# A change to a kernel

A Trainium2 kernel in Tile. Each change is traced through the code before it is run; then its result is given, and at the end why.

## The inputs

From the reference program:

~~~python
D_MODEL = 1024
BATCH = 1
SEQ = 512
DEPTH = 2
N_META = 16
CHUNK = 128
PAD_FRONT = (-N_META) % CHUNK
RET_HEADS = 4
RET_QK_DIM = D_MODEL // 8
RET_V_DIM = 2 * RET_QK_DIM
RET_QK_W = RET_HEADS * RET_QK_DIM
RET_V_W = RET_HEADS * RET_V_DIM
CONV_CH = D_MODEL
CONV_WIDTH = 31
MIX_IN_EVEN = 2 * RET_QK_W + 2 * RET_V_W + 2 * CONV_CH
MIX_OUT_EVEN = RET_V_W + CONV_CH
RET_DECAY_OFFSET = 5.0
ROPE_BASE = 10000.0
SB_HEADS = 16
SB_HEAD_DIM = D_MODEL // SB_HEADS
D_FF = 4 * D_MODEL
EPS = 1e-6
N_EVEN = (DEPTH + 1) // 2
N_ODD = DEPTH // 2
kernel_name = "hybrid_retention_conformer_stickbreaking_trunk"
_first_inputs = setup_inputs
_drawn_inputs = setup_inputs
def setup_inputs(seed: int = 0) -> dict:
    key = jax.random.key(seed)
    ks = jax.random.split(key, 17)
    nrm = lambda kk, shape, s: jax.random.normal(kk, shape, jnp.float32) * s
    return {
        "x": nrm(ks[0], (BATCH, SEQ, D_MODEL), 1.0),
        "meta": nrm(ks[1], (N_META, D_MODEL), 1.0),
        "norm_mix_g": 1.0 + nrm(ks[2], (DEPTH, D_MODEL), 0.02),
        "norm_mlp_g": 1.0 + nrm(ks[3], (DEPTH, D_MODEL), 0.02),
        "even_w_in": nrm(ks[4], (N_EVEN, D_MODEL, MIX_IN_EVEN), D_MODEL ** -0.5),
        "even_ret_gn_g": 1.0 + nrm(ks[5], (N_EVEN, RET_HEADS, RET_V_DIM), 0.02),
        "even_conv_w": nrm(ks[6], (N_EVEN, CONV_WIDTH, CONV_CH), CONV_WIDTH ** -0.5),
        "even_conv_b": nrm(ks[7], (N_EVEN, CONV_CH), 0.01),
        "even_conv_ln_g": 1.0 + nrm(ks[8], (N_EVEN, CONV_CH), 0.02),
        "even_conv_ln_b": nrm(ks[9], (N_EVEN, CONV_CH), 0.01),
        "even_w_out": nrm(ks[10], (N_EVEN, MIX_OUT_EVEN, D_MODEL), MIX_OUT_EVEN ** -0.5),
        "odd_w_qkv": nrm(ks[11], (N_ODD, D_MODEL, 3 * D_MODEL), D_MODEL ** -0.5),
        "odd_q_norm_g": 1.0 + nrm(ks[12], (N_ODD, SB_HEAD_DIM), 0.02),
        "odd_k_norm_g": 1.0 + nrm(ks[13], (N_ODD, SB_HEAD_DIM), 0.02),
        "odd_w_o": nrm(ks[14], (N_ODD, D_MODEL, D_MODEL), D_MODEL ** -0.5),
        "mlp_w1": nrm(ks[15], (DEPTH, D_MODEL, D_FF), D_MODEL ** -0.5),
        "mlp_w2": nrm(ks[16], (DEPTH, D_FF, D_MODEL), D_FF ** -0.5),
    }
def setup_inputs(seed=0):
    import zlib
    import numpy as np
    out = dict(_first_inputs(seed))
    spreads = {}
    factors = {'norm_mlp_g': 2.674,
     'even_ret_gn_g': 6.556,
     'even_conv_b': 6.871,
     'even_conv_ln_g': 5.792,
     'even_conv_ln_b': 8.0,
     'odd_q_norm_g': 8.0,
     'odd_k_norm_g': 8.0}
    for name, (base, spread) in spreads.items():
        noise = np.random.default_rng([zlib.crc32(name.encode()), seed]).standard_normal(out[name].shape)
        drawn = base * np.exp(spread * noise) if base else spread * noise
        out[name] = __import__('jax').numpy.asarray(drawn.astype(out[name].dtype))
    for name, factor in factors.items():
        out[name] = (out[name] * factor).astype(out[name].dtype)
    return out
def setup_inputs(seed=0):
    import zlib
    import numpy as np
    out = dict(_drawn_inputs(seed))
    spreads = {}
    factors = {'even_ret_gn_g': 32.522,
     'even_conv_ln_g': 33.714,
     'even_conv_ln_b': 47.635,
     'odd_q_norm_g': 200.0,
     'odd_k_norm_g': 200.0,
     'norm_mlp_g': 2.932,
     'odd_w_qkv': 4.457,
     'odd_w_o': 4.507}
    for name, (base, spread) in spreads.items():
        noise = np.random.default_rng([zlib.crc32(name.encode()), seed]).standard_normal(out[name].shape)
        drawn = base * np.exp(spread * noise) if base else spread * noise
        out[name] = __import__('jax').numpy.asarray(drawn.astype(out[name].dtype))
    for name, factor in factors.items():
        out[name] = (out[name] * factor).astype(out[name].dtype)
    return out
~~~

## The kernel

This version passes the check below. Parts that the changes do not touch are left out, as marked.

~~~python
import math
from contextlib import ExitStack
import numpy as np
import concourse.bass as bass
import concourse.tile as tile
from concourse import mybir
from concourse._compat import with_exitstack
F32 = mybir.dt.float32
F32R = mybir.dt.float32r
BF16 = mybir.dt.bfloat16
AF = mybir.ActivationFunctionType
ALU = mybir.AluOpType
PSUM = bass.MemoryType.PSUM
P = 128
SEQ = 512
NMETA = 16
T = SEQ + NMETA
HT = T // 2
D = 1024
# ... lines 20 to 25 stand in the diff
PC_NORM = 0
PC_QN = PC_NORM + 4 * NK
PC_KN = PC_QN + 1
PC_CONVW = PC_KN + 1
PC_CONVB = PC_CONVW + NK * TAPS
PC_LNG = PC_CONVB + NK
PC_LNB = PC_LNG + NK
PC_GN = PC_LNB + NK
NPC = PC_GN + NK
CC_ID = 0
CC_ONE = CC_ID + P
CC_BLK = CC_ONE + P
CC_CAUS = CC_BLK + P
CC_COS = CC_CAUS + P
CC_SIN = CC_COS + T
CC_MASK = CC_SIN + T
CC_KDEC = CC_MASK + RH * P
CC_S = CC_KDEC + RH
CC_S2 = CC_S + RH
NCC = CC_S2 + RH
RET_LOGG = [math.log1p(-(2.0 ** (-5.0 - h))) for h in range(RH)]
RET_GC = [math.exp(P * lg) for lg in RET_LOGG]
DBG = None
KA = 6
def unit_order():
    units = []
    for j in range(NK):
        units += [("w_in", 0, 4096 + j * P), ("w_in", 0, 3072 + j * P)]
    for h in range(RH + 1):
        if h < RH:
            units += [("w_in", 0, 512 + h * P), ("w_in", 0, h * P)]
            units += [("w_in", 0, 1024 + h * 256 + e * P) for e in range(2)]
        if h > 0:
            units += [("w_in", 0, 2048 + (h - 1) * 256 + e * P) for e in range(2)]
    for part in range(2):
        units += [("w_out", part * D, m * P) for m in range(NK)]
    units += mlp_units(0)
    for p in range(8):
        units += [("w_qkv", 0, 2 * D + p * P), ("w_qkv", 0, D + p * P), ("w_qkv", 0, p * P)]
# ... lines 65 to 67 left out
    return units
MLP_STEPS = [(1, 0), (1, 1), (2, 0), (1, 2), (2, 1), (1, 3), (2, 2), (2, 3)]
def mlp_units(layer):
    units = []
    for which, c in MLP_STEPS:
        for m in range(NK):
            if which == 1:
                units.append((f"w1_{layer}", 0, c * D + m * P))
            else:
                units.append((f"w2_{layer}", c * D, m * P))
    return units
@with_exitstack
def trunk(ctx, tc, xT, wts, par, con, out):
    nc = tc.nc
    pool = lambda name, **kw: ctx.enter_context(tc.tile_pool(name=name, **kw))
    cp = pool("const", bufs=1)
    wp = pool("wts", bufs=2)
    sp = pool("small", bufs=2)
# ... lines 86 to 137 stand in the diff
    def new_set(pl, tag, name):
        return [
            (pl.tile([P, T], F32R, tag=f"{tag}h{k}", name=f"{name}h{k}"),
             pl.tile([P, T], F32R, tag=f"{tag}l{k}", name=f"{name}l{k}"))
            for k in range(NK)
        ]
    def split(dst, src, n):
        nc.scalar.copy(dst[0][:, :n], src)
        nc.vector.tensor_tensor(dst[1][:, :n], src, dst[0][:, :n].bitcast(F32), ALU.subtract)
    def split_g(dst, src, g, n):
        nc.scalar.activation(dst[0][:, :n], src, AF.Copy, scale=g)
        nc.vector.scalar_tensor_tensor(
            dst[1][:, :n], src, g, dst[0][:, :n].bitcast(F32), ALU.mult, ALU.subtract)
    class Sum:
        def __init__(self, name, n):
            self.acc, self.name, self.n, self.i = None, name, n, 0
        def add(self, src):
            if self.acc is None:
                self.acc = src
                return
            new = sp.tile([P, T], F32, tag="sum", name=f"{self.name}s{self.i}")
            self.i += 1
            nc.gpsimd.tensor_tensor(new[:, :self.n], self.acc, src, ALU.add)
            self.acc = new[:, :self.n]
        def total(self, dst, scale, bias=0.0):
# ... lines 163 to 246 stand in the diff
        r = mp2.tile([P, T], F32, tag=name[0] + "r", name=f"{name}r")
        nc.scalar.copy(two(xs[0:64, :]), ps[64:128])
        nc.scalar.copy(two(xs[64:128, :]), ps[0:64])
# ... lines 250 to 257 stand in the diff
        for e in range(2):
            pv = gemm("w_in", setA, T)
# ... lines 260 to 382 stand in the diff
                if which == 1:
                    hid[c] = new_set(*(mine if c % 2 == 0 else (pl, "C")), f"hid{layer}{c}")
                    for m in range(NK):
                        ps = gemm(f"w1_{layer}", x, n)
                        r = pt2.tile([P, T], F32, tag="r", name=f"r{layer}{c}{m}")[:, :n]
                        q = pt2.tile([P, T], F32, tag="q", name=f"q{layer}{c}{m}")[:, :n]
                        nc.vector.scalar_tensor_tensor(v2(r, n), ps, 0.0, v2(rb[:, :n], n), ALU.max, ALU.mult)
                        dh, dl = hid[c][m]
                        nc.scalar.activation(dh[:, :n], r, AF.Square)
                        nc.scalar.activation(q, r, AF.Square)
                        nc.vector.tensor_tensor(dl[:, :n], q, dh[:, :n].bitcast(F32), ALU.subtract)
                elif c < 3:
                    residual(f"w2_{layer}", hid[c], n)
                else:
                    res = after(hid[c])
        return res
    setE = None
    def after0(x):
        nonlocal setE
        setE = new_set(act, "B", "x2")
        return residual("w2_0", x, T, 1, setE, "n2")
    s = mlp(0, setD, s, T, (actA, "A"), after0)
    if DBG:
        DBG("h_l0", h)
    rb, e2 = rstd(s, "n2", True)
# ... lines 408 to 418 stand in the diff
    blk = ca[:, CC_BLK:CC_BLK + P]
    caus = ap1.tile([P, P], BF16, name="caus")
    nc.vector.tensor_copy(caus, ca[:, CC_CAUS:CC_CAUS + P])
    idb = ap1.tile([P, P], BF16, name="idb")
    nc.vector.tensor_copy(idb, ident)
    Eb = [ap1.tile([P, T - P * q], F32, name=f"E{q}") for q in range(NQ)]
    for q in range(NQ):
        nc.gpsimd.memset(Eb[q][:, 0:1], 1.0)
    Wm = [ap1.tile([P, NQ, 2, MW], F32, name=f"Wm{b}") for b in range(2)]
    vT = ap1.tile([P, T + MW], F32, name="vT")
    nc.gpsimd.memset(vT[:, T:], 0.0)
    KQ = [256, 256, 384, 512]
    wTh = [ap1.tile([P, KQ[k]], F32R, name=f"wTh{k}") for k in range(4)]
    wTl = [ap1.tile([P, KQ[k]], F32R, name=f"wTl{k}") for k in range(4)]
    mTh = ap1.tile([P, SEQ], F32R, name="mTh")
    mTl = ap1.tile([P, SEQ], F32R, name="mTl")
    vm = [ap1.tile([P, 2, 2, 64], F32R, name=f"vm{b}") for b in range(2)]
    for t in (wTh[0][:, P:], wTl[0][:, P:], mTh, mTl, vm[0], vm[1]):
# ... lines 437 to 439 left out
    oT = [ap1.tile([P, SEQ], F32, name=f"oT{p}") for p in range(8)]
    def gemm_parts(what, x, n, ks=range(NK), w=None):
        hi, lo, at = w or (*weights(what), 0)
        state["part"] = state.get("part", 0) + 1
        width = HT if n == T else SEQ
        parts = []
        for hf in range(n // width):
            ps = pqk.tile([P, 512], F32, tag="qk", name=f"qk{state['part']}_{hf}")
            parts.append((slice(hf * width, hf * width + width), ps[:, :width]))
        for i, k in enumerate(ks):
            xh, xl = x[k]
            for t, (a, b) in enumerate(((hi, xh), (hi, xl), (lo, xh))):
                for sl, ps in parts:
                    nc.tensor.matmul(ps, a[:, at + i, :], b[:, sl], start=(i == 0 and t == 0), stop=(i == len(ks) - 1 and t == 2))
        return parts
    def bank(name, tag="at", bufs=None):
        return pat.tile([P, 512], F32, tag=tag, name=name, bufs=bufs)
    pe = bank("pe2", "qs", 1)
    for q in range(NQ):
        nc.tensor.matmul(pe[:, q:q + 1], s.acc[:, q * P:(q + 1) * P], ones[:, 0:1], start=True, stop=True)
    e2t = ap1.tile([P, NQ, 2], F32, name="e2t")
    for a in range(2):
        nc.vector.tensor_scalar(e2t[:, :, a], pe[:, :NQ], EPS / D, EPS * EPS, ALU.mult, ALU.add)
    def queries(p):
        (_, ps), = gemm_parts("w_qkv", setE, SEQ)
        raw = sp.tile([P, T], F32, tag="sum", name=f"qraw{p}")[:, :SEQ]
# ... lines 466 to 472 left out
        sq = sp.tile([P, T], F32, tag="sq", name=f"qsq{p}")[:, :SEQ]
        nc.scalar.activation(sq, pq, AF.Square)
        xv = ap2.tile([P, NQ, 2], F32, tag="qxv", name=f"qxv{p}")
# ... lines 476 to 483 left out
        ys = ap2.tile([P, 2, NQ, 2], F32, tag="qs", name=f"qs{p}")
# ... lines 485 to 487 left out
    def keys(p):
        raw = sp.tile([P, T], F32, tag="sum", name=f"kraw{p}")
        xv = ap1.tile([P, T], F32, tag="hxv", name=f"kxv{p}")
        sq = sp.tile([P, T], F32, tag="sq", name=f"ksq{p}")
        parts = gemm_parts("w_qkv", setE, T)
        for sl, ps in parts:
            nc.scalar.copy(raw[:, sl], ps)
        nc.gpsimd.tensor_tensor(sq, raw, raw, ALU.mult)
        for sl, ps in parts:
# ... lines 497 to 506 left out
    def pair_qkv(p):
        for sl, ps in gemm_parts("w_qkv", setE, T):
# ... lines 509 to 511 left out
        pk = bank(f"pv{p}", "qs", 1)
# ... lines 513 to 520 left out
        for a in range(2):
            r = slice(32 * a, 32 * a + NMETA)
            src = pm[r, a * 64:(a + 1) * 64]
# ... lines 524 to 526 left out
        q, ys = queries(p)
        Q2, K2 = [], []
        for a in range(2):
# ... lines 530 to 532 left out
            for hf in range(2):
                dst = slice(64 * hf, 64 * hf + 64)
# ... lines 535 to 539 left out
    def weights_of(p, a, Q2, K2, ys, wm):
        Ws = []
        for q in range(NQ):
# ... lines 543 to 547 left out
            sg = ap2.tile([P, n], F32, tag=f"sp{q}", name=f"sp{p}{a}{q}", bufs=1)
            if q == 0:
                parts = [(0, HT, 0), (HT, HT, 0)]
            else:
                w = max(n, 256)
                parts = [(T - w, w, w - n)]
            off = 0
            for i, (k0, w, skip) in enumerate(parts):
# ... lines 556 to 563 left out
                nc.scalar.activation(sg[:, off:off + m], pz[:, skip:w], AF.Sigmoid, scale=ys[:, 1, q, a:a + 1])
                off += m
            nc.vector.tensor_tensor_scan(E[:, 1:n], kp[:, :n - 1], zero.to_broadcast([P, n - 1]), 1.0, ALU.mult, ALU.add)
            nc.vector.tensor_tensor(W, sg[:, :nx], E[:, :nx], ALU.mult)
            nc.gpsimd.tensor_tensor(wm[:, q, a, :NMETA], sg[:, nx:n], E[:, nx:n], ALU.mult)
            Ws.append(W)
        return Ws
    def values_of(p, a, Ws, vs):
        for kb in (3, 2, 1, 0):
            nq = (kb + 1) * P
            px = bank(f"pw{p}{a}{kb}")
            for q in range(kb + 1):
                nc.tensor.transpose(px[:, q * P:(q + 1) * P], Ws[q][:, (kb - q) * P:(kb - q + 1) * P], ident)
            nc.scalar.copy(wTh[kb][:, :nq], px[:, :nq])
            nc.vector.tensor_tensor(wTl[kb][:, :nq], px[:, :nq], wTh[kb][:, :nq].bitcast(F32), ALU.subtract)
        po = bank(f"po{p}{a}")
        for kb in (3, 2, 1, 0):
            for t, wt in enumerate((wTh, wTl)):
                nc.tensor.matmul(po[:, :KQ[kb]], vs[:, kb, a], wt[kb],
                                 start=(kb == 3 and t == 0), stop=False)
        return po
    def pair(p, Q2, K2, ys, vs, vmt):
        wm = Wm[p % 2]
        po = []
        for a in range(2):
            Ws = weights_of(p, a, Q2, K2, ys, wm)
            po.append(values_of(p, a, Ws, vs))
        pm = bank(f"pmt{p}")
        for q in range(NQ):
            nc.tensor.transpose(pm[:2 * MW, q * P:(q + 1) * P], wm[:, q], ident)
        nc.scalar.copy(mTh[:2 * MW], pm[:2 * MW])
        nc.vector.tensor_tensor(mTl[:2 * MW], pm[:2 * MW], mTh[:2 * MW].bitcast(F32), ALU.subtract)
        for a in range(2):
            for t, wt in enumerate((mTh, mTl)):
                nc.tensor.matmul(po[a], vmt[:, a], wt, start=False, stop=(t == 1))
            me, other = slice(64 * a, 64 * a + 64), slice(64 * (1 - a), 64 * (1 - a) + 64)
            tmp = ap2.tile([P, SEQ], F32, tag="otmp", name=f"otmp{p}{a}", bufs=1)
            nc.scalar.copy(tmp[me], po[a][other])
            nc.vector.tensor_tensor(oT[p][me], po[a][me], tmp[me], ALU.add)
    for p in range(8):
        pair(p, *pair_qkv(p))
    setO = new_set(act, "B", "oS")
    for p in range(8):
        split(setO[p], oT[p], SEQ)
    for m in range(NK):
        (_, ps), = gemm_parts("w_oa", setO, SEQ, range(KA))
# ... lines 610 to 616 stand in the diff
    for m in range(NK):
        if m % (NK // kb) == 0:
            w = weights("w_ob")
        (_, ps), = gemm_parts("w_ob", setO, SEQ, range(KA, NK), (*w, m % (NK // kb) * kb))
        nc.vector.tensor_tensor(h[m][:, :SEQ], ps, h[m][:, :SEQ], ALU.add)
# ... lines 622 to 628 stand in the diff
            nc.vector.tensor_tensor(h[m][:, :SEQ], ps, h[m][:, :SEQ], ALU.add)
            nc.sync.dma_start(out[m], h[m][:, :SEQ])
    mlp(1, setF, s, SEQ, (act, "B"), after1)
    poolA.close()
    psum.close()
    assert state["unit"] == len(order)
def constants():
    f = np.float32
    c = np.zeros((P, NCC), f)
    half = 64
    inv = (f(10000.0) ** (-np.arange(half, dtype=f) / f(half))).astype(f)
    pos = (639 - np.arange(T)).astype(f)
    ang = (inv[:, None] * pos[None, :]).astype(f).astype(np.float64)
    c[:, CC_COS:CC_COS + T] = np.concatenate([np.cos(ang), np.cos(ang)])
    c[:, CC_SIN:CC_SIN + T] = np.concatenate([-np.sin(ang), np.sin(ang)])
    i = np.arange(P, dtype=np.float64)
    for hd, lg in enumerate(RET_LOGG):
        m = np.where(i[:, None] >= i[None, :], np.exp(lg * i)[:, None], 0.0) * P ** -0.5
# ... lines 647 to 655 left out
def layout(x, meta, norm_mix_g, norm_mlp_g, even_w_in, even_ret_gn_g, even_conv_w, even_conv_b,
# ... lines 657 to 660 left out
    xT = np.ascontiguousarray(tok.T.reshape(NK, P, T))
    mats = {"w_in": a(even_w_in)[0], "w_out": a(even_w_out)[0], "w_qkv": a(odd_w_qkv)[0], "w_o": a(odd_w_o)[0]}
    for layer in range(2):
        mats[f"w1_{layer}"] = a(mlp_w1)[layer]
        mats[f"w2_{layer}"] = a(mlp_w2)[layer]
    order = unit_order()
    wts = np.empty((len(order), P, NK, P), np.float32)
    for u, (name, r, c) in enumerate(order):
        if name == "w_ob":
            kb = NK - KA
            m = mats["w_o"][r:, c:c + D // kb].reshape(kb, P, NK // kb, P)
            wts[u] = m.transpose(1, 2, 0, 3).reshape(P, NK, P)
        else:
            wts[u] = mats["w_o" if name == "w_oa" else name][r:r + D, c:c + P].reshape(NK, P, P).transpose(1, 0, 2)
    cols = lambda v: a(v).reshape(-1, NK, P).transpose(2, 0, 1).reshape(P, -1)
    par = np.concatenate([
# ... lines 677 to 698 left out
~~~

## The check

Each version is built for the chip and then run in the instruction-level simulator with its race detector on. The run must end, and the outputs must be finite and agree with the reference within bounds. A version can fail by a data race, a semaphore race, a deadlock, NaN or inf, wrong values, a read of memory that it has not written, or a refusal by the build. The simulator fills memory that was never written with NaN and refuses most reads of bytes that still belong to an earlier tile. Tile gives a tile its slot at its first write; tiles of one tag take their slots in the order in which the code first writes them, while other ready work may be reordered; a deadlock over slots is found when the kernel is built.

## Change 1, to the kernel above

~~~diff
--- before.py
+++ after.py
@@ -20,6 +20,11 @@
 NK = D // P
 DFF = 4 * D
 TAPS = 31
+TAS = [2,3,3,4,4,5,5,5]
+TAP = .68
+WAIT = 2
+LW = (3,3)
+CAP = 2
 EPS = 1e-6
 RH = 4
 SBH = 16
@@ -86,52 +91,99 @@
     act = pool("act", bufs=1)
     def psums():
         st = ExitStack()
-        return (st, st.enter_context(tc.tile_pool(name="pmm", bufs=2, space=PSUM)),
-                st.enter_context(tc.tile_pool(name="pax", bufs=3, space=PSUM)),
-                st.enter_context(tc.tile_pool(name="pst", bufs=1, space=PSUM)))
-    psum, pmm, pax, pst = psums()
+        return (st, st.enter_context(tc.tile_pool(name="pmm", bufs=2, space=PSUM, reuse_waits="tile")),
+                st.enter_context(tc.tile_pool(name="pax", bufs=4, space=PSUM, reuse_waits="tile")))
+    psum, pmm, pax = psums()
+    pt = cp.tile([P, PC_CONVW], F32, name="pt")
     ca = cp.tile([P, CC_COS], F32, name="ca")
-    nc.scalar.dma_start(ca, con[:, :CC_COS])
-    pt = cp.tile([P, PC_CONVW], F32, name="pt")
-    nc.scalar.dma_start(pt, par[:, :PC_CONVW])
     ident = ca[:, CC_ID:CC_ID + P]
     ones = ca[:, CC_ONE:CC_ONE + P]
     col = lambda c: pt[:, c:c + 1]
     mcol = lambda c: ptm[:, c - PC_CONVW:c - PC_CONVW + 1]
     h = [act.tile([P, T], F32, name=f"h{m}") for m in range(NK)]
-    for m in range(NK):
-        nc.sync.dma_start(h[m], xT[m])
     state = {"unit": 0}
     order = unit_order()
-    WB = 3
-    def weights(what):
+    raws, ready = [], []
+    def load():
+        u = len(raws)
+        raws.append(wp.tile([P, NK, P], F32, tag="raw", name=f"raw{u}", bufs=2))
+        nc.sync.dma_start(raws[u], wts[u])
+    def prepare():
         u = state["unit"]
-        assert order[u][0] == what, (order[u], what)
+        if u == len(order):
+            return
         state["unit"] = u + 1
-        raw = wp.tile([P, NK, P], F32, tag="raw", name=f"raw{u}", bufs=3)
-        nc.sync.dma_start(raw, wts[u])
-        hi = wp.tile([P, NK, P], F32R, tag="whi", name=f"whi{u}", bufs=2)
-        lo = wp.tile([P, NK, P], F32R, tag="wlo", name=f"wlo{u}", bufs=2)
-        nc.scalar.copy(hi, raw)
-        eng = nc.gpsimd if u < 34 else nc.vector
-        eng.tensor_tensor(lo, raw, hi.bitcast(F32), ALU.subtract)
+        if u == len(raws):
+            load()
+        hi = wp.tile([P, NK, P], F32R, tag="whi", name=f"whi{u}", bufs=3)
+        lo = wp.tile([P, NK, P], F32R, tag="wlo", name=f"wlo{u}", bufs=3)
+        nc.scalar.copy(hi, raws[u])
+        eng = nc.gpsimd if 3 <= u < 48 else nc.vector
+        eng.tensor_tensor(lo, raws[u], hi.bitcast(F32), ALU.subtract)
+        if eng is nc.vector:
+            between.spent(1.1)
+        ready.append((order[u][0], hi, lo))
+    def weights(what, ahead=True):
+        name, hi, lo = ready.pop(0)
+        assert name == what, (name, what)
+        if ahead:
+            prepare()
         return hi, lo
     def two(ap):
         return ap.rearrange("p (a b) -> p a b", a=2)
-    def gemm(what, x, n, ks=range(NK)):
-        hi, lo = weights(what)
+    class Between:
+        def __init__(self):
+            self.chains, self.fill, self.left, self.put_off = [], None, 0.0, []
+        def later(self, us, op, *args):
+            self.put_off.append((us, op, args))
+        def step(self, us=1.36):
+            self.left += us
+            late, self.put_off = self.put_off, []
+            for chain in list(self.chains):
+                took = next(chain, self)
+                if took is self:
+                    self.chains.remove(chain)
+                elif took:
+                    self.left += took[0] - took[1]
+            for took, op, args in late:
+                op(*args)
+                self.left -= took
+            self.left = min(self.left, CAP)
+            while self.fill and self.left > 0:
+                took = next(self.fill, None)
+                if took is None:
+                    break
+                self.left -= took
+        def spent(self, us):
+            self.left -= us
+        def chain_up(self):
+            while self.chains or self.put_off:
+                self.chains = [c for c in self.chains if next(c, self) is not self]
+                late, self.put_off = self.put_off, []
+                for _, op, args in late:
+                    op(*args)
+        def finish(self):
+            self.chain_up()
+            for _ in self.fill:
+                pass
+            self.fill = None
+    between = Between()
+    def products(ps, w, k, x, first, last):
+        hi, lo = w
+        for t, (a, b) in enumerate(((hi, x[0]), (hi, x[1]), (lo, x[0]))):
+            for sl, p in ps:
+                nc.tensor.matmul(p, a[:, k, :], b[:, sl], start=(first and t == 0), stop=(last and t == 2))
+    def gemm(what, x, n, at=NK):
+        w = weights(what)
         ps = pmm.tile([P, 2, 512], F32, tag="mm", name=f"mm{state['unit']}")
-        halves = [(0, HT), (1, HT)] if n == T else [(0, SEQ)]
-        w = HT if n == T else SEQ
-        last = len(ks) - 1
-        for i, k in enumerate(ks):
-            xh, xl = x[k]
-            for t, (a, b) in enumerate(((hi, xh), (hi, xl), (lo, xh))):
-                for hf, _ in halves:
-                    nc.tensor.matmul(
-                        ps[:, hf, :w], a[:, k, :], b[:, hf * w:hf * w + w],
-                        start=(i == 0 and t == 0), stop=(i == last and t == 2),
-                    )
+        width = HT if n == T else SEQ
+        halves = [(slice(i * width, i * width + width), ps[:, i, :width]) for i in range(n // width)]
+        for k in range(NK):
+            if k == at:
+                between.chain_up()
+            products(halves, w, k, x[k], k == 0, k == NK - 1)
+            if k % 2:
+                between.step()
         return ps[:, :, :HT] if n == T else ps[:, 0, :SEQ]
     def v2(ap, n):
         return two(ap) if n == T else ap
@@ -163,84 +215,213 @@
             w = HT if self.n == T else SEQ
             for hf in range(self.n // w):
                 sl = slice(hf * w, hf * w + w)
-                ps = pst.tile([P, 512], F32, tag="st", name=f"{self.name}ps{hf}")[:, :w]
+                ps = pax.tile([P, 512], F32, tag="ax", name=f"{self.name}ps{hf}")[:, :w]
                 nc.tensor.matmul(ps, ones, self.acc[:, sl], start=True, stop=True)
                 nc.vector.tensor_scalar(dst[:, sl], ps, scale, bias, ALU.mult, ALU.add)
     def square(src, n, name):
         sq = sp.tile([P, T], F32, tag="sq", name=name)
-        nc.scalar.square(sq[:, :n], src) if hasattr(nc.scalar, "square") else nc.scalar.activation(sq[:, :n], src, AF.Square)
+        nc.scalar.activation(sq[:, :n], src, AF.Square)
         return sq[:, :n]
+    def rsqrt_table(y, t, xv):
+        nc.scalar.activation(y, xv, AF.Abs_reciprocal_sqrt)
+        nc.scalar.activation(t, y, AF.Square)
+    def rsqrt_newton(y, t, xv):
+        nc.vector.scalar_tensor_tensor(t, t, -0.5, xv, ALU.mult, ALU.mult)
+        nc.vector.scalar_tensor_tensor(y, t, 1.5, y, ALU.add, ALU.mult)
     def rsqrt(dst, xv, shape, name, pl=None, tag="rs"):
         full = [P, shape[1]] if shape[1] < SEQ else [P, T]
-        y0 = dst
         t = (pl or sp).tile(full, F32, tag=f"{tag}t", name=f"{name}t", bufs=1)[:, :shape[1]]
-        nc.scalar.activation(y0, xv, AF.Abs_reciprocal_sqrt)
-        nc.scalar.activation(t, y0, AF.Square)
-        nc.vector.scalar_tensor_tensor(t, t, -0.5, xv, ALU.mult, ALU.mult)
-        nc.vector.scalar_tensor_tensor(dst, t, 1.5, y0, ALU.add, ALU.mult)
-    def rstd(sums, name, scaled=False, pl=None):
+        rsqrt_table(dst, t, xv)
+        rsqrt_newton(dst, t, xv)
+    def rstd(sums, name, scaled=False, pl=None, tag="rb"):
         n = sums.n
         xv = sp.tile([P, T], F32, tag="xv", name=f"{name}xv", bufs=1)
         sums.total(xv, 1.0 / D, EPS)
-        rb = (pl or sp).tile([P, T], F32, tag="rb", name=f"{name}rb", bufs=1)
+        rb = (pl or sp).tile([P, T], F32, tag=tag, name=f"{name}rb", bufs=1)
         rsqrt(rb[:, :n], xv[:, :n], [P, n], name)
         if scaled:
             nc.vector.tensor_scalar(xv[:, :n], xv[:, :n], EPS, None, ALU.mult)
             return rb, xv
         return rb
+    def residual(what, x, n, norm=None, xset=None, name="", keep=True):
+        s = Sum(name, n) if norm is not None else None
+        for m in range(NK):
+            ps = gemm(what, x, n)
+            nc.vector.tensor_tensor(v2(h[m][:, :n], n), ps, v2(h[m][:, :n], n), ALU.add)
+            if norm is not None:
+                split_g(xset[m], h[m][:, :n], col(PC_NORM + norm * NK + m), n)
+                s.add(square(h[m][:, :n], n, f"{name}q{m}"))
+        return s
     poolA = ExitStack()
-    actA = poolA.enter_context(tc.tile_pool(name="actA", bufs=1))
+    actA = poolA.enter_context(tc.tile_pool(name="actA", bufs=1, reuse_waits="tile"))
     mix = ExitStack()
-    mp = mix.enter_context(tc.tile_pool(name="mix", bufs=1))
-    mp2 = mix.enter_context(tc.tile_pool(name="mix2", bufs=2))
+    mp = mix.enter_context(tc.tile_pool(name="mix", bufs=1, reuse_waits="tile"))
+    mp2 = mix.enter_context(tc.tile_pool(name="mix2", bufs=2, reuse_waits="tile"))
     ctm = mp.tile([P, NCC - CC_COS], F32, name="ctm")
-    nc.scalar.dma_start(ctm, con[:, CC_COS:])
     ptm = mp.tile([P, NPC - PC_CONVW], F32, name="ptm")
-    nc.scalar.dma_start(ptm, par[:, PC_CONVW:])
     ct = lambda c, n=1: ctm[:, c - CC_COS:c - CC_COS + n]
+    HW = T + TAPS - 1
+    hdn = [mp.tile([P, HW], F32, name=f"hdn{j}") for j in range(NK)]
     setA = new_set(actA, "A", "xn")
+    setB = new_set(act, "B", "og")
+    engines = {nc.tensor.engine, nc.vector.engine, nc.scalar.engine, nc.gpsimd.engine}
+    manual = ExitStack()
+    manual.enter_context(tc.manual_schedule(engines=engines))
+    warm = cp.tile([P, 1], F32, name="warm")
+    nc.vector.memset(warm, 1.0)
+    nc.scalar.activation(warm, warm, AF.Abs_reciprocal_sqrt)
+    for j in range(NK):
+        nc.gpsimd.memset(hdn[j][:, T:], 0.0)
+    nc.sync.dma_start(pt, par[:, :PC_CONVW])
+    load()
+    for m in range(NK):
+        nc.sync.dma_start(h[m], xT[m])
+        if m == 0:
+            load()
+    nc.sync.dma_start(ca, con[:, :CC_COS])
+    load()
+    nc.sync.dma_start(ptm, par[:, PC_CONVW:])
+    nc.sync.dma_start(ctm, con[:, CC_COS:])
+    prepare()
     s = Sum("n0", T)
+    ws, ps01 = [], []
     for m in range(NK):
         split_g(setA[m], h[m], col(PC_NORM + m), T)
-        s.add(square(h[m], T, f"n0q{m}"))
+        if m == 0:
+            prepare()
+            for i in range(2):
+                ws.append(weights("w_in", False))
+                ps = pmm.tile([P, 2, 512], F32, tag="mm", name=f"mm0_{i}")
+                ps01.append((ps, [(slice(f * HT, f * HT + HT), ps[:, f, :HT]) for f in range(2)]))
+        if m % 2:
+            sq = mp2.tile([P, T], F32, tag="kr", name=f"n0q{m}")
+            nc.vector.tensor_tensor(sq, h[m], h[m], ALU.mult)
+        else:
+            sq = mp2.tile([P, T], F32, tag="qr", name=f"n0q{m}")
+            nc.scalar.activation(sq, h[m], AF.Square)
+        s.add(sq)
+        for w, (_, halves) in zip(ws, ps01):
+            products(halves, w, m, setA[m], m == 0, m == NK - 1)
+    prepare()
+    prepare()
     rb0 = rstd(s, "n0")
-    HW = T + TAPS - 1
-    hdn = [mp.tile([P, HW], F32, name=f"hdn{j}") for j in range(NK)]
+    ysum = Sum("ys", T)
+    gated_in = []
     def conv(j):
-        acc = [mp2.tile([P, T], F32, tag=f"acc{e}", name=f"acc{j}_{e}", bufs=1) for e in range(2)]
+        x = hdn[j]
         tap = lambda s: mcol(PC_CONVW + j * TAPS + TAPS - 1 - s)
-        nc.vector.tensor_scalar(acc[0], hdn[j][:, 0:T], tap(0), mcol(PC_CONVB + j), ALU.mult, ALU.add)
-        nc.vector.tensor_scalar(acc[1], hdn[j][:, 1:1 + T], tap(1), None, ALU.mult)
-        for s in range(2, TAPS):
+        acc = [mp2.tile([P, T], F32, tag=f"acc{e}", name=f"acc{j}_{e}", bufs=1) for e in range(3)]
+        TA = TAS[j]
+        side = list(range(TA))
+        for s in range(TA, TAPS):
             a = acc[s % 2]
-            nc.vector.scalar_tensor_tensor(a, hdn[j][:, s:s + T], tap(s), a, ALU.mult, ALU.add)
-        nc.vector.tensor_tensor(hdn[j][:, :T], acc[0], acc[1], ALU.add)
-        ysum.add(hdn[j][:, :T])
-    ysum = Sum("ys", T)
-    BIG = 20000
-    def background(f, *a):
-        keep = tc.cur_priority
-        tc.cur_priority = state.setdefault("bg", keep + BIG)
-        f(*a)
-        state["bg"] = tc.cur_priority
-        tc.cur_priority = keep
-    def normed(ps, name):
-        t = mp2.tile([P, T], F32, tag="xnf", name=name)
-        nc.vector.tensor_tensor(two(t), ps, two(rb0), ALU.mult)
+            if s < TA + 2:
+                nc.vector.tensor_scalar(a, x[:, s:s + T], tap(s), None, ALU.mult)
+            else:
+                nc.vector.scalar_tensor_tensor(a, x[:, s:s + T], tap(s), a, ALU.mult, ALU.add)
+            yield TAP
+            if side and (s - TA) % 5 == 1:
+                e = side.pop(0)
+                if e == 0:
+                    nc.scalar.activation(acc[2], x[:, 0:T], AF.Identity, scale=tap(0), bias=mcol(PC_CONVB + j))
+                    continue
+                t = mp2.tile([P, T], F32, tag="ctap", name=f"ctap{j}_{e}", bufs=1)
+                nc.scalar.activation(t, x[:, e:e + T], AF.Copy, scale=tap(e))
+                nc.gpsimd.tensor_tensor(acc[2], acc[2], t, ALU.add)
+        nc.vector.tensor_tensor(x[:, :T], acc[0], acc[1], ALU.add)
+        nc.gpsimd.tensor_tensor(x[:, :T], x[:, :T], acc[2], ALU.add)
+        ysum.add(x[:, :T])
+        yield TAP
+    def wait(n):
+        for _ in range(n):
+            yield
+    free = []
+    def conv_all():
+        for j in range(NK):
+            while len(gated_in) <= j:
+                yield None
+            yield from conv(j)
+        yield from wait(LW[0])
+        mu = mp2.tile([P, T], F32, tag="ctap", name="mu", bufs=1)
+        ysum.total(mu, 1.0 / D)
+        yield 0.8
+        s = Sum("ln", T)
+        for j in range(NK):
+            y = hdn[j][:, :T]
+            nc.vector.tensor_tensor(y, y, mu, ALU.subtract)
+            s.add(square(y, T, f"lnq{j}"))
+            yield 0.65
+            if j % 2:
+                yield None
+        yield from wait(LW[1])
+        xv = sp.tile([P, T], F32, tag="xv", name="lnxv", bufs=1)
+        s.total(xv, 1.0 / D, EPS)
+        yield 0.8
+        yield None
+        rl = mp2.tile([P, T], F32, tag="acc2", name="lnrb", bufs=1)
+        t = sp.tile([P, T], F32, tag="rst", name="lnt", bufs=1)
+        rsqrt_table(rl, t, xv)
+        yield from wait(2)
+        rsqrt_newton(rl, t, xv)
+        yield 1.4
+        while not free:
+            yield None
+        sets = new_set(actA, "A", "cv")
+        free.append(sets)
+        sg = {}
+        for j in range(NK + 3):
+            if j >= 3:
+                hi, lo = sets[j - 3]
+                nc.vector.tensor_tensor(lo, hdn[j - 3][:, :T], hi.bitcast(F32), ALU.subtract)
+                yield 0.65
+            if 2 <= j < NK + 2:
+                y = hdn[j - 2][:, :T]
+                nc.vector.tensor_tensor(y, y, sg.pop(j - 2), ALU.mult)
+                nc.scalar.copy(sets[j - 2][0], y)
+                yield 0.65
+            if j < NK:
+                y = hdn[j][:, :T]
+                sg[j] = mp2.tile([P, T], F32, tag=("acc0", "acc1", "sg")[j % 3], name=f"lsg{j}", bufs=1 + j % 3 // 2)
+                nc.vector.tensor_tensor(y, y, rl, ALU.mult)
+                nc.scalar.activation(sg[j], y, AF.Sigmoid, scale=mcol(PC_LNG + j), bias=mcol(PC_LNB + j))
+                nc.gpsimd.tensor_scalar(y, y, mcol(PC_LNG + j), mcol(PC_LNB + j), ALU.mult, ALU.add)
+                yield 0.65
+            yield None
+    def normed(parts, name):
+        t = mp2.tile([P, T], F32, tag="xnf", name=name, bufs=1)
+        for sl, ps in parts:
+            v = (lambda x: two(x)) if sl.stop - sl.start == T else (lambda x: x)
+            nc.vector.tensor_tensor(v(t[:, sl]), ps, v(rb0[:, sl]), ALU.mult)
+        between.spent(0.65)
         return t
-    for j in range(NK):
-        nc.gpsimd.memset(hdn[j][:, T:], 0.0)
-        t = normed(gemm("w_in", setA, T), f"gt{j}")
+    whole = lambda ps: [(slice(0, T), ps)]
+    def gate(j, parts):
+        t = normed(parts, f"gt{j}")
         sg = mp2.tile([P, T], F32, tag="sg", name=f"sg{j}")
         nc.scalar.activation(sg, t, AF.Sigmoid)
         nc.gpsimd.tensor_tensor(sg, sg, rb0, ALU.mult)
-        pa = gemm("w_in", setA, T)
-        nc.vector.tensor_tensor(two(hdn[j][:, :T]), pa, two(sg), ALU.mult)
-        background(conv, j)
-    setB = new_set(act, "B", "og")
+        return sg
+    def value(j, ps, sg):
+        nc.vector.tensor_tensor(two(hdn[j][:, :T]), ps, two(sg), ALU.mult)
+        gated_in.append(j)
+        between.spent(0.65)
+    w = weights("w_in", False)
+    halves = [(slice(f * HT, f * HT + HT), pax.tile([P, 512], F32, tag="ax", name=f"mm2_{f}")[:, :HT]) for f in range(2)]
+    for k in range(NK):
+        products(halves, w, k, setA[k], k == 0, k == NK - 1)
+    v2d = lambda i: ps01[i][0][:, :, :HT]
+    value(0, v2d(1), gate(0, whole(v2d(0))))
+    prepare()
+    sg = gate(1, halves)
+    between.fill = conv_all()
+    value(1, gemm("w_in", setA, T), sg)
     cos, sin = ct(CC_COS, T), ct(CC_SIN, T)
-    for t in (cos, sin):
-        nc.gpsimd.tensor_tensor(t, t, rb0, ALU.mult)
+    for j in range(2, NK):
+        sg = gate(j, whole(gemm("w_in", setA, T)))
+        value(j, gemm("w_in", setA, T), sg)
+        if j in (2, 3):
+            t = (cos, sin)[j - 2]
+            nc.gpsimd.tensor_tensor(t, t, rb0, ALU.mult)
     CH = [(512, 16), (384, P), (256, P), (128, P), (0, P)]
     def rotary(ps, name):
         xs = mp2.tile([P, T], F32, tag="rox", name=f"{name}x")
@@ -250,8 +431,9 @@
         nc.vector.tensor_tensor(two(r), ps, two(cos), ALU.mult)
         nc.gpsimd.tensor_tensor(xs, xs, sin, ALU.mult)
         nc.gpsimd.tensor_tensor(r, r, xs, ALU.add)
+        between.spent(0.65)
         return r
-    def projected(hd):
+    def head(hd):
         kr = rotary(gemm("w_in", setA, T), f"k{hd}")
         qr = rotary(gemm("w_in", setA, T), f"q{hd}")
         vt = []
@@ -260,123 +442,122 @@
             v = mp2.tile([P, T], F32, tag=f"vT{e}", name=f"vT{hd}_{e}", bufs=1)
             nc.vector.tensor_tensor(two(v), pv, two(rb0), ALU.mult)
             vt.append(v)
-        return kr, qr, vt
+            between.spent(0.65)
+        between.chains.append(retention(hd, kr, qr, vt))
+    held = {}
     def retention(hd, kr, qr, vt):
+        yield from wait(2)
         kdec = ct(CC_KDEC + hd)
         mask = ct(CC_MASK + hd * P, P)
         mv = mp2.tile([P, 5, 2], F32, tag="mv", name=f"mv{hd}", bufs=2)
         nc.gpsimd.memset(mv, 1.0)
         os_ = []
-        Pst = None
-        for c, (c0, n) in enumerate(CH):
-            cs = slice(c0, c0 + n)
-            pv = pax.tile([P, 512], F32, tag="ax", name=f"pv{hd}_{c}")
-            for e in range(2):
-                nc.tensor.transpose(pv[:n, e * P:(e + 1) * P], vt[e][:, cs], ident)
-            nc.tensor.transpose(pv[:n, 2 * P:3 * P], kr[:, cs], ident)
-            vk = mp2.tile([P, 2 * P], F32, tag="vk", name=f"vk{hd}_{c}")
-            nc.scalar.copy(vk[:n], pv[:n, :2 * P])
-            kt = mp2.tile([P, P], F32, tag="kt", name=f"kt{hd}_{c}")
-            nc.scalar.activation(kt[:n], pv[:n, 2 * P:3 * P], AF.Copy, scale=kdec[:n])
-            po = pax.tile([P, 512], F32, tag="ax", name=f"po{hd}_{c}")
-            nc.tensor.matmul(po[:n, 256:256 + n], kr[:, cs], qr[:, cs], start=True, stop=True)
-            st = mp2.tile([P, P], F32, tag="st", name=f"st{hd}_{c}")
-            nc.vector.tensor_tensor(st[:n, :n], po[:n, 256:256 + n], mask[:n, :n], ALU.mult)
-            nc.tensor.matmul(po[:n, :256], st[:n, :n], vk[:n], start=True, stop=Pst is None)
-            if Pst is not None:
-                nc.tensor.matmul(po[:n, :256], qr[:, cs], Pst, start=False, stop=True)
-            bs = mp2.tile([P, 6], F32, tag="bs", name=f"bs{hd}_{c}")
-            nc.vector.bn_stats(bs[:n], po[:n, :256])
-            nc.vector.bn_aggr(mv[:n, c, :], bs[:n])
-            o = mp2.tile([P, 256], F32, tag=f"o{c}", name=f"o{hd}_{c}", bufs=1)
-            nc.scalar.copy(o[:n], po[:n, :256])
-            os_.append(o)
-            if c < 4:
-                pk = pax.tile([P, 512], F32, tag="ax", name=f"pk{hd}_{c}")
-                nc.tensor.matmul(pk[:, :256], kt[:n], vk[:n], start=True, stop=True)
-                new = mp2.tile([P, 256], F32, tag="P", name=f"P{hd}_{c}")
-                if Pst is None:
-                    nc.vector.tensor_copy(new, pk[:, :256])
-                else:
-                    nc.vector.scalar_tensor_tensor(new, Pst, RET_GC[hd], pk[:, :256], ALU.mult, ALU.add)
-                Pst = new
-        return mv, os_
-    def gated(hd, mv, os_):
-        gs = []
-        for e in range(2):
-            t = normed(gemm("w_in", setA, T), f"rgt{hd}_{e}")
-            sg = mp2.tile([P, T], F32, tag="sg", name=f"rsg{hd}_{e}")
-            nc.scalar.activation(sg, t, AF.Sigmoid)
-            g = mp2.tile([P, T], F32, tag=f"gs{e}", name=f"gs{hd}_{e}", bufs=1)
-            nc.vector.scalar_tensor_tensor(g, t, mcol(PC_GN + 2 * hd + e), sg, ALU.mult, ALU.mult)
-            gs.append(g)
+        Pst = old = None
+        for c in range(len(CH) + 1):
+            if c < len(CH):
+                c0, n = CH[c]
+                cs = slice(c0, c0 + n)
+                pv = pax.tile([P, 512], F32, tag="ax", name=f"pv{hd}_{c}")
+                nc.tensor.matmul(pv[:n, 384:384 + n], kr[:, cs], qr[:, cs], start=True, stop=True)
+                for e in range(2):
+                    nc.tensor.transpose(pv[:n, e * P:(e + 1) * P], vt[e][:, cs], ident)
+                nc.tensor.transpose(pv[:n, 2 * P:3 * P], kr[:, cs], ident)
+                st = mp2.tile([P, P], F32, tag="st", name=f"st{hd}_{c}")
+                nc.vector.tensor_tensor(st[:n, :n], pv[:n, 384:384 + n], mask[:n, :n], ALU.mult)
+                vk = mp2.tile([P, 2 * P], F32, tag="vk", name=f"vk{hd}_{c}")
+                nc.scalar.copy(vk[:n], pv[:n, :2 * P])
+                kt = mp2.tile([P, P], F32, tag="kt", name=f"kt{hd}_{c}")
+                nc.scalar.activation(kt[:n], pv[:n, 2 * P:3 * P], AF.Copy, scale=kdec[:n])
+                new = cs, n, st, vk, kt
+            if old:
+                cs, n, st, vk, kt = old
+                b = c - 1
+                po = pax.tile([P, 512], F32, tag="ax", name=f"po{hd}_{b}")
+                nc.tensor.matmul(po[:n, :256], st[:n, :n], vk[:n], start=True, stop=Pst is None)
+                if Pst is not None:
+                    nc.tensor.matmul(po[:n, :256], qr[:, cs], Pst, start=False, stop=True)
+                if b < 4:
+                    nc.tensor.matmul(po[:, 256:], kt[:n], vk[:n], start=True, stop=True)
+                    st_ = mp2.tile([P, 256], F32, tag="P", name=f"P{hd}_{b}")
+                    if Pst is None:
+                        nc.vector.tensor_copy(st_, po[:, 256:])
+                    else:
+                        nc.vector.scalar_tensor_tensor(st_, Pst, RET_GC[hd], po[:, 256:], ALU.mult, ALU.add)
+                    Pst = st_
+                bs = mp2.tile([P, 6], F32, tag="bs", name=f"bs{hd}_{b}")
+                nc.vector.bn_stats(bs[:n], po[:n, :256])
+                nc.vector.bn_aggr(mv[:n, b, :], bs[:n])
+                o = mp2.tile([P, 256], F32, tag=f"o{b}", name=f"o{hd}_{b}")
+                nc.scalar.copy(o[:n], po[:n, :256])
+                os_.append(o)
+            old = new
+            yield 1.7, 1.2
+            yield from wait(WAIT - 1)
         sc = ct(CC_S + hd)
         sc2 = ct(CC_S2 + hd)
         xv = mp2.tile([P, 5], F32, tag="gxv", name=f"gxv{hd}")
         nc.vector.tensor_scalar(xv, mv[:, :, 1], sc2, EPS, ALU.mult, ALU.add)
         rs = mp2.tile([P, 5], F32, tag="grs", name=f"grs{hd}")
-        rsqrt(rs, xv, [P, 5], f"gn{hd}", mp2, "gn")
+        t = mp2.tile([P, 5], F32, tag="gnt", name=f"gnt{hd}")
+        rsqrt_table(rs, t, xv)
+        yield 0, 0.1
+        yield None
+        rsqrt_newton(rs, t, xv)
         nc.vector.tensor_scalar(rs, rs, sc, None, ALU.mult)
         for c, (c0, n) in enumerate(CH):
             nc.vector.tensor_scalar(os_[c][:n], os_[c][:n], mv[:n, c, 0:1], rs[:n, c:c + 1], ALU.subtract, ALU.mult)
+        yield 0, 2.2
+        yield None
+        held[hd] = os_
+    def gating(hd):
         for e in range(2):
-            es = slice(e * P, (e + 1) * P)
-            pt_ = pax.tile([P, 512], F32, tag="ax", name=f"pt{hd}_{e}")
-            px_ = pax.tile([P, 512], F32, tag="ax", name=f"px{hd}_{e}")
-            for c, (c0, n) in enumerate(CH):
-                d = px_[:, :NMETA] if c == 0 else pt_[:, c0:c0 + P]
-                nc.tensor.transpose(d, os_[c][:n, es], ident[:n, :n])
-            og = mp2.tile([P, T], F32, tag="xnf", name=f"og{hd}_{e}")
-            nc.vector.tensor_tensor(og[:, :SEQ], pt_, gs[e][:, :SEQ], ALU.mult)
-            nc.vector.tensor_tensor(og[:, SEQ:], px_[:, :NMETA], gs[e][:, SEQ:], ALU.mult)
-            split(setB[2 * hd + e], og, T)
-    def conv_norm():
-        mu = mp2.tile([P, T], F32, tag="mu", name="mu", bufs=1)
-        ysum.total(mu, 1.0 / D)
-        s = Sum("ln", T)
-        for j in range(NK):
-            y = hdn[j][:, :T]
-            nc.vector.tensor_tensor(y, y, mu, ALU.subtract)
-            s.add(square(y, T, f"lnq{j}"))
-        return rstd(s, "ln", pl=mp2)
-    held = None
-    for hd in range(RH + 1):
-        kqv = projected(hd) if hd < RH else None
-        if hd == RH - 1:
-            rl = conv_norm()
-        if held:
-            gated(hd - 1, *held)
-        held = retention(hd, *kqv) if kqv else None
+            t = normed(whole(gemm("w_in", setA, T)), f"rgt{hd}_{e}")
+            sg = mp2.tile([P, T], F32, tag="sg", name=f"rsg{hd}_{e}")
+            nc.scalar.activation(sg, t, AF.Sigmoid)
+            g = mp2.tile([P, T], F32, tag="gs", name=f"gs{hd}_{e}")
+            between.later(0.7, nc.vector.scalar_tensor_tensor, g, t, mcol(PC_GN + 2 * hd + e), sg, ALU.mult, ALU.mult)
+            between.chains.append(gated(hd, e, g))
+    def gated(hd, e, g):
+        yield None
+        while hd not in held:
+            yield None
+        es = slice(e * P, (e + 1) * P)
+        px_ = pax.tile([P, 512], F32, tag="ax", name=f"px{hd}_{e}")
+        pt_ = pax.tile([P, 512], F32, tag="ax", name=f"pt{hd}_{e}")
+        for c, (c0, n) in enumerate(CH):
+            d = px_[:, :NMETA] if c == 0 else pt_[:, c0:c0 + P]
+            nc.tensor.transpose(d, held[hd][c][:n, es], ident[:n, :n])
+        nc.vector.tensor_tensor(g[:, :SEQ], pt_, g[:, :SEQ], ALU.mult)
+        nc.vector.tensor_tensor(g[:, SEQ:], px_[:, :NMETA], g[:, SEQ:], ALU.mult)
+        hi, lo = setB[2 * hd + e]
+        nc.scalar.copy(hi, g)
+        between.later(0.65, nc.vector.tensor_tensor, lo, g, hi.bitcast(F32), ALU.subtract)
+        yield 0.6, 0.8
+    head(0)
+    head(1)
+    gating(0)
+    head(2)
+    gating(1)
+    head(3)
+    gating(2)
+    gating(3)
+    free.append(True)
+    def plus(m, ps):
+        nc.vector.tensor_tensor(two(h[m]), ps, two(h[m]), ALU.add)
+        between.spent(0.65)
     for m in range(NK):
-        ps = gemm("w_out", setB, T)
-        nc.vector.tensor_tensor(two(h[m]), ps, two(h[m]), ALU.add)
-    setC = new_set(actA, "A", "cv")
-    for j in range(NK):
-        y = hdn[j][:, :T]
-        sg = mp2.tile([P, T], F32, tag="sg", name=f"lsg{j}")
-        tt = mp2.tile([P, T], F32, tag="xnf", name=f"ltt{j}")
-        nc.vector.tensor_tensor(y, y, rl, ALU.mult)
-        nc.scalar.activation(sg, y, AF.Sigmoid, scale=mcol(PC_LNG + j), bias=mcol(PC_LNB + j))
-        nc.gpsimd.tensor_scalar(tt, y, mcol(PC_LNG + j), mcol(PC_LNB + j), ALU.mult, ALU.add)
-        nc.vector.tensor_tensor(tt, tt, sg, ALU.mult)
-        split(setC[j], tt, T)
-    def residual(what, x, n, norm=None, xset=None, name="", keep=True):
-        s = Sum(name, n) if norm is not None else None
-        for m in range(NK):
-            ps = gemm(what, x, n)
-            nc.vector.tensor_tensor(v2(h[m][:, :n], n), ps, v2(h[m][:, :n], n), ALU.add)
-            if norm is not None:
-                split_g(xset[m], h[m][:, :n], col(PC_NORM + norm * NK + m), n)
-                s.add(square(h[m][:, :n], n, f"{name}q{m}"))
-        return s
+        plus(m, gemm("w_out", setB, T, NK - 2 if m == 0 else NK))
+    between.finish()
+    setC = free[1]
     setD = new_set(act, "B", "x1")
     s = residual("w_out", setC, T, 2, setD, "n1")
+    manual.close()
     mix.close()
     if DBG:
         DBG("h_mix0", h)
     def mlp(layer, x, s, n, mine, after):
         rb = rstd(s, f"m{layer}")
-        with tc.tile_pool(name=f"mlp{layer}", bufs=1) as pl, tc.tile_pool(name=f"mlpt{layer}", bufs=2) as pt2:
+        with tc.tile_pool(name=f"mlp{layer}", bufs=1, reuse_waits="tile") as pl, tc.tile_pool(name=f"mlpt{layer}", bufs=2, reuse_waits="tile") as pt2:
             hid = {}
             res = None
             for which, c in MLP_STEPS:
@@ -408,11 +589,11 @@
     poolA.close()
     psum.close()
     att = ExitStack()
-    ap1 = att.enter_context(tc.tile_pool(name="att1", bufs=1))
-    ap2 = att.enter_context(tc.tile_pool(name="att2", bufs=2))
+    ap1 = att.enter_context(tc.tile_pool(name="att1", bufs=1, reuse_waits="tile"))
+    ap2 = att.enter_context(tc.tile_pool(name="att2", bufs=2, reuse_waits="tile"))
     attp = ExitStack()
-    pqk = attp.enter_context(tc.tile_pool(name="pqk", bufs=3, space=PSUM))
-    pat = attp.enter_context(tc.tile_pool(name="pat", bufs=4, space=PSUM))
+    pqk = attp.enter_context(tc.tile_pool(name="pqk", bufs=3, space=PSUM, reuse_waits="tile"))
+    pat = attp.enter_context(tc.tile_pool(name="pat", bufs=4, space=PSUM, reuse_waits="tile"))
     NQ, MW = 4, 32
     zero = ap1.tile([P, 1], F32, name="zero")
     nc.gpsimd.memset(zero, 0.0)
@@ -610,7 +791,7 @@
         nc.vector.tensor_tensor(h[m][:, :SEQ], ps, h[m][:, :SEQ], ALU.add)
     att.close()
     poolA = ExitStack()
-    actA = poolA.enter_context(tc.tile_pool(name="actA", bufs=1))
+    actA = poolA.enter_context(tc.tile_pool(name="actA", bufs=1, reuse_waits="tile"))
     setF = new_set(actA, "A", "x3")
     s = Sum("n3", SEQ)
     kb = NK - KA
@@ -622,7 +803,7 @@
         split_g(setF[m], h[m][:, :SEQ], col(PC_NORM + 3 * NK + m), SEQ)
         s.add(square(h[m][:, :SEQ], SEQ, f"n3q{m}"))
     attp.close()
-    psum, pmm, pax, pst = psums()
+    psum, pmm, pax = psums()
     def after1(x):
         for m in range(NK):
             ps = gemm("w2_1", x, SEQ)
~~~

### Trace

1. The diff, in order.
   - New constants: `TAS`, `TAP`, `WAIT=2`, `LW=(3,3)`, `CAP=2`.
   - PSUM: `pmm` 2 bufs, `pax` 4 bufs (was 3), `pst` gone; pools gain `reuse_waits="tile"`.
   - Weights: `load`/`prepare`/`weights`; `raw` 2 slots, `whi`/`wlo` 3 each.
   - `Between` places retention (chains) and conv (fill) inside `gemm` steps.
   - `Sum.total` moves to tag `ax`; `rsqrt` is split in two; `residual` moves up.
   - Four engines enter `manual_schedule`; there are new startup loads and a first loop over two units.
   - `conv`, `conv_all`, `gate`, `value`, `head`, `retention`, `gating` and `gated` are rewritten.
   - `att`, `mlp` and the second `psums()` get the new argument.

2. PSUM. `pmm` tiles are [P,2,512] F32, 2 banks × 2 = 4, and `pax` is 4 × 1. The total is 8 of 8 banks. In attention `pqk` 3, `pat` 4 and `qs` 1 are as before. No stale `pst` use appears in the printed lines.

3. Weight slots: can program order close a circle? `load` 0, 1, 2: raw2 waits for raw0's readers, which are `prepare()` 0. Those need only raw0, loaded ahead of raw2. Hi/lo 0 and 1 are prepared, then 2 (third slot). Unit 3 takes slot 0, whose products (m 0..7) are already emitted. Unit 4 comes after unit 2's products and takes slot 1, used by unit 1. At every later `gemm`, pop i then prepare i+2 takes the slot of i−1, whose products stand earlier. At the end `prepare` returns at `u == len(order)`, so two are left for two pops and the final assert holds. `w_ob` keeps its pair over several m, and its slot is retaken only one pop later. No circle.

4. Do names and units match? Units run gate0, value0, gate1, value1. `ps01` takes 0 and 1, `halves` takes 2, `value(1, gemm(...))` takes 3. Heads follow `unit_order`: head0, head1, gating0, head2, gating1, head3, gating2, gating3. Matched. The last three `gemm` calls share the name `mm{len(order)}`; nothing printed says that names must be unique.

5. First loop. `split_g(setA[m])` precedes `products` for each m. Each half of each unit has its own bank, so start=True at m=0 cannot clear another open group. `n0q` tiles in `kr`/`qr` are consumed by `s.add` in order. `ones` lies in `ca`, loaded before the sum's matmul by tracked dependency. `hdn[j][:, T:]` is memset by GpSimd, and the last tap reads to 30+528=558=HW.

6. Retention's steps, the main suspicion: can `vT{e}` (bufs=1) be rewritten before its last read is emitted? A `gemm` gives 4 steps. After head(0) the chain waits in steps 1 and 2; c=0 runs in step 3, c=1 in 5, c=4 in 11, the last po in 13. `vT1_0` is written after head(1)'s third `gemm`, step 12. The last transpose of the old tile is in step 11, so it is earlier in program order. For heads 2 and 3 a gating pair adds 8 steps. `kr`/`qr` have two slots, and head(2) writes its first after step 24. `vk`, `kt`, `st`: tile c+1 retakes c−1's slot, whose po matmuls were emitted in step c. Closed.

7. Is `setB` complete before `w_out` reads it? The chain has 2+12+4=18 yields, and the 19th next sets `held`. For head 3, gating(2) and gating(3) give 16 steps; m=0 of `w_out` gives 17 at k=1, 18 at k=3, 19 at k=5. Within that step `gated(3,0)` and `gated(3,1)` follow in the list, and `chain_up` at k==6 issues both delayed `lo` writes. Products at k=6 and 7 come after. Heads 0–2 finish earlier: `held[2]` at 19 of the 24 steps through head(3), and its gated work in the following gemms. So no product reads an unwritten `setB` tile.

8. Delayed ops. `g` is written by `later` in the next `gemm`'s first step; `gated` yields once first, so it reads `g` at the earliest one step on. `xnf` has one slot; its next write follows four steps, after that delayed read. `gs(3,0)` retakes `gs(2,0)`, whose `lo` subtraction stands in gating(2)'s second gemm. `o{b}` has two slots: o of head 2 starts after gated(0,1), which runs in head(2)'s early steps.

9. PSUM in retention. Scores take columns 384:512 of `pv`, transposes 0:384. In `po` the first group (columns 0:256) ends before the start=True write into 256:512. The Trainium skill's page on PSUM says that `first_mm` clears bits and keeps data, so the finished `po[:n, :256]` stays readable. `Pst` accumulation has no start in between.

10. Conv. With TA=2 the side ops fire at s−TA 1 and 6; with TA=5 at 1, 6, 11, 16, 21, within 0..25. All taps are taken once: `acc[2]` starts at e=0 with bias, and acc0/acc1 start at TA and TA+1. `conv(j)` waits for `gated_in`. `mu` takes `ctap` after the conv tiles end, `lnrb` takes `acc2` after its last read. `lsg0` in `acc0` is popped at j=2 and `lsg3` written at j=3. `setC` is written only after `free.append(True)`, behind all `setA` products. `finish()` drains the rest before `residual`.

11. SBUF in bytes in the mix phase, 32-byte rounding.
   - const 2240; wts 8192+24576=32768; small 7×2112=14784.
   - h 16896; B 33792; A 33792.
   - mix 6336+1120+8×2240=25376.
   - mix2: 17×2112=35904; mv 128, st 1024, vk 2048, kt 1024, P 2048, bs 64, o 10240, three small 192, giving 52672.

   The sum is 212320. The skill's SBUF page gives about 208 KiB usable. It fits with about 500 bytes to spare. The attention phase grows by 4096 bytes; its tiles partly stand in lines left out, so that total cannot be formed.

12. Operands. GpSimd never touches PSUM in the new lines, each VectorE op has at most one PSUM tensor input, and `Identity` with column scale and bias has the same form as the Sigmoid call. `ps` as [P,2,264] matches `two` of `rb0`, and plain halves of 264 columns match `rb0`'s slices.

13. Weighing: every slot reuse followed has its last reader earlier in the fixed order. The riskiest are `vT{e}` (step 11 before the write after step 12), `setB[6..7]` closed by `between.chain_up()`, and the margin of about 500 bytes. The remaining risk is in the unseen attention space and the builder's handling of `manual_schedule` and `reuse_waits`. The forecast is that it passes.

Verdict before the run: it passes the check (chance of passing: 78 in 100).

### Result

The version passed the check.

## Why change 1 passed

A near version read memory that it had not written, or went out of bounds:

~~~text
RuntimeError: Attempt to read data for sbuf tensor ogl6_131 (id: 55) accessed memory that's uninitialized
~~~

From that version to this one:

~~~diff
--- before.py
+++ after.py
@@ -157,12 +157,15 @@
         def spent(self, us):
             self.left -= us
+        def chain_up(self):
+            while self.chains or self.put_off:
+                self.chains = [c for c in self.chains if next(c, self) is not self]
+                late, self.put_off = self.put_off, []
+                for _, op, args in late:
+                    op(*args)
         def finish(self):
-            for g in self.chains + [self.fill] * (self.fill is not None):
-                for _ in g:
-                    pass
-            self.chains, self.fill = [], None
-            for _, op, args in self.put_off:
-                op(*args)
-            self.put_off = []
+            self.chain_up()
+            for _ in self.fill:
+                pass
+            self.fill = None
     between = Between()
     def products(ps, w, k, x, first, last):
@@ -171,5 +174,5 @@
             for sl, p in ps:
                 nc.tensor.matmul(p, a[:, k, :], b[:, sl], start=(first and t == 0), stop=(last and t == 2))
-    def gemm(what, x, n):
+    def gemm(what, x, n, at=NK):
         w = weights(what)
         ps = pmm.tile([P, 2, 512], F32, tag="mm", name=f"mm{state['unit']}")
@@ -177,4 +180,6 @@
         halves = [(slice(i * width, i * width + width), ps[:, i, :width]) for i in range(n // width)]
         for k in range(NK):
+            if k == at:
+                between.chain_up()
             products(halves, w, k, x[k], k == 0, k == NK - 1)
             if k % 2:
@@ -542,5 +547,5 @@
         between.spent(0.65)
     for m in range(NK):
-        plus(m, gemm("w_out", setB, T))
+        plus(m, gemm("w_out", setB, T, NK - 2 if m == 0 else NK))
     between.finish()
     setC = free[1]
~~~

The weakest place is the first `w_out` product group. `retention(3, ...)` yields 2+12+4=18 times, so its 19th resumption sets `held[hd] = os_`. `gating(2)` and `gating(3)` supply 16 steps; the steps after k=1, 3 and 5 of m=0 are the 17th, 18th and 19th. In that 19th step the two `gated(3, ...)` chains copy `hi` of `setB[6]` and `setB[7]`, but put off their `lo` subtraction through `between.later`. The next `step()` comes only after k=7.

`gemm("w_out", setB, T, NK - 2 if m == 0 else NK)` makes `if k == at: between.chain_up()` run before the k=6 products. It loops while `self.chains or self.put_off`, so both `lo` writes stand before `products` reads `x[1]`.

The near version had the plain `gemm("w_out", setB, T)`. Its k=6 product is issued with the `lo` of `setB[6]` unwritten. The message names `ogl6_131` as uninitialized, and `new_set(act, "B", "og")` gives that name. Tile orders a read after writes already issued, so a generator that issues the write later leaves the read on empty bytes.

The trace in hindsight. The forecast was right. Step 7 decided it: its 18 yields, 16 prior steps and 19th step at k=5 all recount, and it names `chain_up` at k==6. Step 11 has one false count: "The attention phase grows by 4096 bytes". One more 4096-byte weight slot plus the 32-byte `warm` tile in the const pool makes 4128. Its mix total of 212320 and the margin of about 500 bytes recount. Step 13 overstates one point: "every slot reuse followed has its last reader earlier in the fixed order" does not hold for `raw2`, whose `load()` is written before the first `prepare()`, the reader of `raw0` in the same slot. Step 3 had argued that case rightly: the load waits for that reader, which needs only `raw0`. Step 11 left the attention total open because its tiles are partly left out, and step 13 left open how the builder handles `manual_schedule` and `reuse_waits`; the pass settles both for build and simulator. It also settles step 4's doubt over the shared `mm` name. A run on a chip: not run.

To carry over. Where generators interleave producer work with a consumer's loop, count resumptions up to the last write, deferred operations included, and compare that with the iteration that first reads it. The last write, by ordinary steps or at a drain point, must stand before that read in issue order.
